# Split of the weight pool into a raw pool and a weights pool that is released and reopened at an offset late in the output projection, an offset ahead of the tail pool, and the adaLN bias loaded directly into its accumulator

A Trainium2 kernel in Tile, reviewed for correctness before it was run.

## The reference

~~~python
import jax, jax.numpy as jnp
from jax import lax
import numpy as np
D_MODEL = 2048
BATCH = 1
SEQ = 512
DEPTH = 1
CHUNK = 64
HG_HEADS = 8
HG_KDIM = 128
HG_VDIM = 128
HG_FDIM = HG_HEADS * HG_KDIM
HG_WIDTH = HG_HEADS * HG_VDIM
F_MIN = 1e-6
SA_HEADS = 16
SA_KV_LATENT = 256
SA_Q_RANK = 512
SA_V_DIM = 64
SA_WIDTH = SA_HEADS * SA_V_DIM
IDX_HEADS = 16
IDX_DIM = 64
TOPK_MAX = 256
Q_BLOCK = 128
MASK_VALUE = -1e30
D_FF = ((8 * D_MODEL + 3 * 256 - 1) // (3 * 256)) * 256
ALPHA = (2 * DEPTH) ** 0.25
BETA = (8 * DEPTH) ** -0.25
ADA_SCALE = 0.1
IN_SPLITS = (HG_FDIM, HG_FDIM, HG_WIDTH, HG_WIDTH, SA_Q_RANK, SA_KV_LATENT, IDX_DIM, IDX_HEADS, D_MODEL, D_MODEL)
D_IN = sum(IN_SPLITS)
HG_I_START = 2 * HG_FDIM
kernel_name = 'hybrid_hgrn2_dsa_deepnorm_encoder'
def _split_points(sizes):
    pts, acc = [], 0
    for s in sizes[:-1]:
        acc += s
        pts.append(acc)
    return pts
def layer_norm(x, g, b, eps=1e-5):
    xf = x.astype(jnp.float32)
    mu = jnp.mean(xf, -1, keepdims=True)
    var = jnp.mean(jnp.square(xf - mu), -1, keepdims=True)
    return ((xf - mu) * lax.rsqrt(var + eps)).astype(x.dtype) * g + b
def rms_norm(x, g, eps=1e-6):
    xf = x.astype(jnp.float32)
    return (xf * lax.rsqrt(jnp.mean(xf * xf, -1, keepdims=True) + eps)).astype(x.dtype) * g
def alibi_slopes(n):
    return jnp.exp2(-8.0 * (jnp.arange(n, dtype=jnp.float32) + 1.0) / n)
def hgrn_lower_bounds(lb_logits):
    p = jax.nn.softmax(lb_logits.astype(jnp.float32), axis=0)
    return jnp.cumsum(p, axis=0) - p[0:1]
def hgrn2_chunkwise(q, k, v, log_f):
    B, L, H, K = q.shape
    V = v.shape[-1]
    nc = L // CHUNK
    def to_chunks(t):
        return t.astype(jnp.float32).reshape(B, nc, CHUNK, H, t.shape[-1]).transpose(1, 0, 3, 2, 4)
    causal = jnp.tril(jnp.ones((CHUNK, CHUNK), bool))[:, :, None]
    def step(S, inp):
        qt, kt, vt, ft = inp
        b = jnp.cumsum(ft, axis=2)
        b_last = b[:, :, -1:, :]
        o_inter = jnp.einsum('bhtk,bhkv->bhtv', qt * jnp.exp(b), S)
        diff = b[:, :, :, None, :] - b[:, :, None, :, :]
        decay = jnp.where(causal, jnp.exp(jnp.where(causal, diff, 0.0)), 0.0)
        scores = jnp.einsum('bhtk,bhtsk,bhsk->bhts', qt, decay, kt)
        o_intra = jnp.einsum('bhts,bhsv->bhtv', scores, vt)
        S_new = jnp.exp(b_last[:, :, 0, :])[..., None] * S + jnp.einsum('bhsk,bhsv->bhkv', kt * jnp.exp(b_last - b), vt)
        return S_new, o_inter + o_intra
    S0 = jnp.zeros((B, H, K, V), jnp.float32)
    _, o = lax.scan(step, S0, (to_chunks(q), to_chunks(k), to_chunks(v), to_chunks(log_f)))
    return o.transpose(1, 0, 3, 2, 4).reshape(B, L, H, V)
def dsa_attention(q, c_kv, q_idx, k_idx, idx_w, slopes):
    B, L, H, C = q.shape
    n_sel = min(TOPK_MAX, L // 4)
    nblk = L // Q_BLOCK
    pos = jnp.arange(L)
    key_chunk = pos // CHUNK
    scale = C ** -0.5
    def blocks(t):
        return jnp.moveaxis(t.reshape(B, nblk, Q_BLOCK, *t.shape[2:]), 1, 0)
    def one_block(inp):
        qb, qib, wb, pb = inp
        q_chunk = pb // CHUNK
        isc = jax.nn.relu(jnp.einsum('bqhd,bsd->bqhs', qib, k_idx))
        isc = jnp.einsum('bqhs,bqh->bqs', isc, wb).astype(jnp.float32)
        admissible = key_chunk[None, :] <= q_chunk[:, None]
        isc = jnp.where(admissible[None], isc, MASK_VALUE)
        _, sel = lax.top_k(isc, n_sel)
        kv = jax.vmap(lambda t, i: t[i])(c_kv, sel)
        valid = (sel // CHUNK) <= q_chunk[None, :, None]
        dist = jnp.abs(pb[None, :, None] - sel).astype(jnp.float32)
        s = jnp.einsum('bqhc,bqkc->bqhk', qb, kv).astype(jnp.float32) * scale
        s = s - slopes[None, None, :, None] * dist[:, :, None, :]
        s = jnp.where(valid[:, :, None, :], s, MASK_VALUE)
        p = jax.nn.softmax(s, axis=-1).astype(kv.dtype)
        return jnp.einsum('bqhk,bqkc->bqhc', p, kv)
    o = lax.map(one_block, (blocks(q), blocks(q_idx), blocks(idx_w), pos.reshape(nblk, Q_BLOCK)))
    return jnp.moveaxis(o, 0, 1).reshape(B, L, H, C)
def mixer_sublayer(h, lb, slopes, w_in, g_hg, w_pa, g_cq, g_ckv, w_uq, w_iq, w_uv, w_pb, w_out):
    B, L, _ = h.shape
    proj = h @ w_in
    q_a, f_a, i_a, g_a, c_q, c_kv, k_idx, idx_w, gate_a, gate_b = jnp.split(proj, _split_points(IN_SPLITS), axis=-1)
    heads = lambda t: t.reshape(B, L, HG_HEADS, -1)
    lb_h = lb.reshape(HG_HEADS, HG_KDIM)
    f = lb_h + (1.0 - lb_h) * jax.nn.sigmoid(heads(f_a).astype(jnp.float32))
    log_f = jnp.log(jnp.clip(f, F_MIN, 1.0))
    k_a = 1.0 - f
    o_a = hgrn2_chunkwise(heads(q_a), k_a, heads(i_a), log_f).astype(h.dtype)
    y_a = (rms_norm(o_a, g_hg.reshape(HG_HEADS, HG_VDIM)) * jax.nn.silu(heads(g_a))).reshape(B, L, HG_WIDTH)
    c_q = rms_norm(c_q, g_cq)
    q_b = (c_q @ w_uq).reshape(B, L, SA_HEADS, SA_KV_LATENT)
    c_kv = rms_norm(c_kv, g_ckv)
    q_idx = (c_q @ w_iq).reshape(B, L, IDX_HEADS, IDX_DIM)
    idx_w = idx_w * (IDX_HEADS ** -0.5 * IDX_DIM ** -0.5)
    o_b = dsa_attention(q_b, c_kv, q_idx, k_idx, idx_w, slopes)
    y_b = jnp.einsum('blhc,hcv->blhv', o_b, w_uv).reshape(B, L, SA_WIDTH)
    merged = jax.nn.sigmoid(gate_a) * (y_a @ w_pa) + jax.nn.sigmoid(gate_b) * (y_b @ w_pb)
    return merged @ w_out
def swiglu(h, w_gate, w_up, w_down):
    return (jax.nn.silu(h @ w_gate) * (h @ w_up)) @ w_down
def setup_inputs(seed: int = 0) -> dict:
    key = jax.random.key(seed)
    ks = jax.random.split(key, 22)
    nrm = lambda k, shape, s: jax.random.normal(k, shape, jnp.float32) * s
    gain = lambda k, shape: 1.0 + 0.02 * jax.random.normal(k, shape, jnp.float32)
    col_scale = jnp.ones((D_IN,), jnp.float32).at[HG_I_START:HG_I_START + HG_WIDTH].set(BETA)
    return {
        'x': nrm(ks[0], (BATCH, SEQ, D_MODEL), 1.0),
        'c': nrm(ks[1], (BATCH, D_MODEL), 1.0),
        'w_ada': nrm(ks[2], (DEPTH, D_MODEL, 6 * D_MODEL), ADA_SCALE * D_MODEL ** -0.5),
        'b_ada': nrm(ks[3], (DEPTH, 6 * D_MODEL), 0.01),
        'w_in': nrm(ks[4], (DEPTH, D_MODEL, D_IN), D_MODEL ** -0.5) * col_scale,
        'lb_logits': nrm(ks[5], (DEPTH, HG_FDIM), 0.5),
        'g_hg': gain(ks[6], (DEPTH, HG_WIDTH)),
        'w_pa': nrm(ks[7], (DEPTH, HG_WIDTH, D_MODEL), HG_WIDTH ** -0.5),
        'g_cq': gain(ks[8], (DEPTH, SA_Q_RANK)),
        'g_ckv': gain(ks[9], (DEPTH, SA_KV_LATENT)),
        'w_uq': nrm(ks[10], (DEPTH, SA_Q_RANK, SA_HEADS * SA_KV_LATENT), SA_Q_RANK ** -0.5),
        'w_iq': nrm(ks[11], (DEPTH, SA_Q_RANK, IDX_HEADS * IDX_DIM), SA_Q_RANK ** -0.5),
        'w_uv': nrm(ks[12], (DEPTH, SA_HEADS, SA_KV_LATENT, SA_V_DIM), BETA * SA_KV_LATENT ** -0.5),
        'w_pb': nrm(ks[13], (DEPTH, SA_WIDTH, D_MODEL), SA_WIDTH ** -0.5),
        'w_out': nrm(ks[14], (DEPTH, D_MODEL, D_MODEL), BETA * D_MODEL ** -0.5),
        'ln1_g': gain(ks[15], (DEPTH, D_MODEL)),
        'ln1_b': nrm(ks[16], (DEPTH, D_MODEL), 0.01),
        'w_gate': nrm(ks[17], (DEPTH, D_MODEL, D_FF), D_MODEL ** -0.5),
        'w_up': nrm(ks[18], (DEPTH, D_MODEL, D_FF), BETA * D_MODEL ** -0.5),
        'w_down': nrm(ks[19], (DEPTH, D_FF, D_MODEL), BETA * D_FF ** -0.5),
        'ln2_g': gain(ks[20], (DEPTH, D_MODEL)),
        'ln2_b': nrm(ks[21], (DEPTH, D_MODEL), 0.01),
    }
def reference(x, c, w_ada, b_ada, w_in, lb_logits, g_hg, w_pa, g_cq, g_ckv, w_uq, w_iq, w_uv, w_pb, w_out, ln1_g, ln1_b, w_gate, w_up, w_down, ln2_g, ln2_b):
    lbs = hgrn_lower_bounds(lb_logits)
    slopes = alibi_slopes(SA_HEADS)
    cond = jax.nn.silu(c)
    for l in range(DEPTH):
        mod = (cond @ w_ada[l] + b_ada[l])[:, None, :]
        sh_m, sc_m, gt_m, sh_f, sc_f, gt_f = jnp.split(mod, 6, axis=-1)
        h = x * (1.0 + sc_m) + sh_m
        y = mixer_sublayer(h, lbs[l], slopes, w_in[l], g_hg[l], w_pa[l], g_cq[l], g_ckv[l], w_uq[l], w_iq[l], w_uv[l], w_pb[l], w_out[l])
        x = layer_norm(ALPHA * x + (1.0 + gt_m) * y, ln1_g[l], ln1_b[l])
        h = x * (1.0 + sc_f) + sh_f
        y = swiglu(h, w_gate[l], w_up[l], w_down[l])
        x = layer_norm(ALPHA * x + (1.0 + gt_f) * y, ln2_g[l], ln2_b[l])
    return x
_drawn_inputs = setup_inputs
def setup_inputs(seed=0):
    import zlib
    import numpy as np
    out = dict(_drawn_inputs(seed))
    spreads = {}
    factors = {'b_ada': 4.862,
     'g_hg': 31.037,
     'g_cq': 6.17,
     'g_ckv': 8.0,
     'ln1_g': 2.703,
     'ln1_b': 5.713,
     'ln2_g': 8.242,
     'ln2_b': 15.888}
    for name, (base, spread) in spreads.items():
        noise = np.random.default_rng([zlib.crc32(name.encode()), seed]).standard_normal(out[name].shape)
        drawn = base * np.exp(spread * noise) if base else spread * noise
        out[name] = __import__('jax').numpy.asarray(drawn.astype(out[name].dtype))
    for name, factor in factors.items():
        out[name] = (out[name] * factor).astype(out[name].dtype)
    return out
~~~

## The kernel before

This version passed the check below.

Parts that the change does not touch are left out, as marked.

~~~python
import math
from contextlib import ExitStack
import concourse.bass as bass
import concourse.tile as tile
from concourse import mybir
from concourse._compat import with_exitstack
FT = mybir.dt.float32
FR = mybir.dt.float32r
U8 = mybir.dt.uint8
AF = mybir.ActivationFunctionType
OP = mybir.AluOpType
P = 128
D = 2048
T = 512
NT = T // P
KD = D // P
DEPTH = 1
CHUNK = 64
HGH = 8
QR = 512
KVL = 256
SAH = 16
SAV = 64
IDH = 16
IDD = 64
DFF = 5632
NF = DFF // P
NSEL = 128
F_MIN = 1e-6
ALPHA = (2 * DEPTH) ** 0.25
C_CQ, C_KI = 4096, 4864
C_GA, C_GB = 4944, 6992
WA = QR + KVL
NEG = -1e30
TAKEN = -3e38
FAR = 1e33
NRAW = 5
NW = 4
NHEAP = 38
NSTAY = 15
NPRE = 4
NSMALL = 14
PART = 4
NPART = NF // PART
EARLY = {3 + h + 4 * i: ("e", h, 4 * i) for i in range(4) for h in range(4) if h + 4 * i < 13}
EARLY[1] = ("v", 0, 0)
LATE = {h - 1: ("e", h, 12) for h in (1, 2, 3)}
AHEAD = 4
OUT_STAY = (0, 1, 2, 3)
def first_keys():
# ... lines 51 to 71 left out
    stay = [("out", 3, i) for i in OUT_STAY]
    for c in range(4):
        for i in range(8):
            ks += [("out", c, i)] * (("out", c, i) not in ks)
            if c in (1, 2) and i % 4 == 3:
                ks.append(stay.pop(0))
    return ks
def down_keys():
    def down(n):
        return [("down", f, c) for c in range(4) for f in (2 * n, 2 * n + NP2)]
    ks = [k for n in range(NPART - 1) for k in down(n)]
    stay = [k for k in down(NPART - 1) if k[2]]
    for k in down(NPART - 2)[1::2]:
        ks.insert(ks.index(k) + 1, stay.pop(0))
    return ks + [k for k in down(NPART - 1) if not k[2]] + stay
SEVEN = ("p1", "q7", "r6", "p2", "q5", "q4", "p3")
DOWN_SEVEN = ("p1", "q7", "r6", "q5", "p3", "p2", "q4")
NP2 = NF // 2
def block_keys():
    return [(kind, f, i) for f in range(NF) for kind in ("gate", "up") for i in range(2)]
def stream_keys():
    return first_keys() + block_keys() + down_keys()
@with_exitstack
def layer_kernel(ctx, tc, ws, wa, wada, xt, x, cin, bada, lbl, ghg, gcq, gckv, ln1c, lnrow, ident, lvm, dist, out):
    nc = tc.nc
    mmul = nc.tensor.matmul
    cp = ctx.enter_context(tc.tile_pool(name="const", bufs=1))
    wp = ctx.enter_context(tc.tile_pool(name="weights", bufs=NW))
    bp = ctx.enter_context(tc.tile_pool(name="big", bufs=8))
    hp = tc.alloc_tile_pool(name="heap", bufs=NHEAP, side="right")
    pp = ctx.enter_context(tc.tile_pool(name="psum", bufs=8, space=bass.MemoryType.PSUM))
    dp = ctx.enter_context(tc.tile_pool(name="dram", bufs=1, space=bass.MemoryType.DRAM))
    ctx.enter_context(tc.manual_schedule())
    def heap(name, dt=FT, w=T):
        return hp.tile([P, w], dt, name=name, tag="h")
    def passing(name, dt=FT):
        return xp.tile([P, 4, T], dt, name=name, tag="x")
    def big(name, dt=FR):
        return bp.tile([P, 4, T], dt, name=name, tag="big")
    def bank(name):
        return pp.tile([P, T], FT, name=name, tag="ps")
    id_t = cp.tile([P, P], FT, name="id_t")
    one_t = cp.tile([P, P], FT, name="one_t")
    lvm_t = cp.tile([P, 7, 256], U8, name="lvm_t")
    idm_t = cp.tile([P, T], U8, name="idm_t")
    bada_t = cp.tile([P, 96], FT, name="bada_t")
    ada = cp.tile([P, 96], FT, name="ada")
    ada1 = cp.tile([P, 96], FT, name="ada1")
    lb_t = cp.tile([P, DEPTH, HGH], FT, name="lb_t")
    ghg_t = cp.tile([P, HGH], FT, name="ghg_t")
    gcq_t = cp.tile([P, QR // P], FT, name="gcq_t")
    gckv_t = cp.tile([P, KVL // P], FT, name="gckv_t")
    ln1c_t = cp.tile([P, 2, KD], FT, name="ln1c_t")
    eps6 = cp.tile([P, 1], FT, name="eps6")
    eps5 = cp.tile([P, 1], FT, name="eps5")
    idxw = cp.tile([P, NT, IDH], FT, name="idxw")
    lbc = cp.tile([P, HGH], FT, name="lbc")
    lb1 = cp.tile([P, HGH], FT, name="lb1")
    cond = cp.tile([P, D], FT, name="cond", tag="row")
    nc.sync.dma_start(cond[:1], cin)
    nc.scalar.dma_start(bada_t, bada)
    nc.gpsimd.memset(one_t, 1.0)
    nc.gpsimd.memset(eps6, 1e-6)
    nc.gpsimd.memset(eps5, 1e-5)
    spread = [bank(f"cond{i}") for i in range(4)]
    for i in range(4):
        mmul(spread[i], one_t[:1], cond[:1, i * T:(i + 1) * T], start=True, stop=True)
    for i in range(4):
        nc.scalar.activation(cond[:, i * T:(i + 1) * T], spread[i], AF.Silu)
    for n in range(28):
        mmul(spread[n % 4][:, :P], one_t, one_t, start=True, stop=True)
    del spread
    class Side:
        def __init__(self):
            self.lanes = []
            self.count = 0
        def add(self, lane, gen):
            while len(self.lanes) <= lane:
                self.lanes.append([])
            self.lanes[lane].append(gen)
        def step(self):
            for lane in self.lanes:
                while lane:
                    try:
                        next(lane[0])
                        break
                    except StopIteration:
                        lane.pop(0)
        def drain(self, lane):
            while self.lanes[lane]:
                try:
                    next(self.lanes[lane][0])
                except StopIteration:
                    self.lanes[lane].pop(0)
    side = Side()
    def mm(*a, **k):
        mmul(*a, **k)
        side.count += 1
        if side.count % 12 == 0:
            W.split_to(W.due)
            side.step()
    def mm3(ps, ahi, alo, bhi, blo, first, last, f=None, **k):
        f = f or mm
        f(ps, ahi, bhi, start=first, stop=False, **k)
        f(ps, ahi, blo, start=False, stop=False, **k)
        f(ps, alo, bhi, start=False, stop=last, **k)
    def ada_dot(raw, j, n, parts):
        init = bada_t[:, j:j + 1] if n == 0 else ada[:, j:j + 1]
        w = D // parts
        nc.vector.tensor_tensor_reduce(raw, raw, cond[:, n * w:n * w + w], scale=1.0, scalar=init,
                                       op0=OP.mult, op1=OP.add, accum_out=ada[:, j:j + 1])
    keys = first_keys()
    at_row = {k: n for n, k in enumerate(stream_keys())}
    ada_rest = [(j, half) for blk in (2, 4, 3, 5) for j in range(blk * 16, blk * 16 + 16) for half in range(2)]
    first_ada = keys.index(("v", 0, 2))
    entries = []
    for k in range(KD):
        parts = 1 if 0 < k < 12 else 4
        dots = [("a", j, n, parts) for n in range(parts) for j in (16 + k, k)]
        if k:
            entries += dots + [("x", k), ("A", k)]
        else:
            entries += dots[:-2] + [("A", k), ("x", k)] + dots[-2:]
        if k in EARLY:
            entries.append(("w", keys.index(EARLY[k])))
    for i in range(len(EARLY), len(keys)):
        entries.append(("w", i))
        if i >= first_ada and ada_rest:
            entries.append(("a",) + ada_rest.pop(0) + (2,))
            if keys[i][0] in ("ga", "gb") and keys[i][1] >= 6 and ada_rest:
                entries.append(("a",) + ada_rest.pop(0) + (2,))
    assert not ada_rest
    place_of = {e: n for n, e in enumerate(entries)}
    def split(src, hi, lo, engine=nc.vector):
        nc.scalar.activation(hi, src, AF.Copy)
        engine.tensor_sub(lo, src, hi.bitcast(FT))
    class Stream:
        def __init__(self, keys, entries):
            self.keys, self.entries = keys, entries
            self.place_of = {e: n for n, e in enumerate(entries)}
            self.raw = {}
            self.ready = {}
            self.ndma = 0
# ... lines 215 to 217 left out
            self.cuts = {}
            self.scale = {}
            self.held = {}
        def room(self, kind):
            if kind[0] == "a" and kind[3] == 1:
                return "big", 6 - 2 * (kind[1] % KD // 4)
            if kind[0] == "a" and kind[3] == 4:
                return "heap", NSMALL
            if kind[0] == "x":
                return "xk", 4
            return "raw", NRAW
        def load_to(self, e):
            while self.ndma < len(self.entries):
                kind = self.entries[self.ndma]
                pool, most = self.room(kind)
                if self.ndma >= e and sum(self.room(self.entries[n])[0] == pool for n in self.raw) >= most:
                    break
                if pool == "big":
# ... lines 236 to 238 left out
                else:
                    r = wp.tile([P, 1024], FT, name="raw", tag="raw", bufs=NRAW)
# ... lines 241 to 246 left out
                else:
                    w = D // kind[3]
                    nc.sync.dma_start(r, wada[kind[1]][:, kind[2] * w:kind[2] * w + w])
                self.raw[self.ndma] = r
                self.ndma += 1
        def round_to(self, goal):
            while self.nhi <= min(goal, len(self.entries) - 1):
# ... lines 254 to 256 left out
                if kind[0] == "a":
                    ada_dot(self.raw.pop(e), *kind[1:])
                elif kind[0] == "x":
                    self.ready[kind] = self.raw.pop(e)
                else:
                    r = self.raw[e]
                    key = self.keys[kind[1]] if kind[0] == "w" else kind
                    if key[0] in self.scale:
                        self.scale[key[0]](r, key)
                    place = self.held.get(key, self.pair)
                    dst = place()
                    n = WA if kind[0] == "A" else 1024
                    if isinstance(dst, list):
                        cuts = [(r[:, i * T:i * T + T], hi, lo) for i, (hi, lo) in enumerate(dst)]
                    else:
                        cuts = [(r[:, :n], dst[0][:, :n], dst[1][:, :n])]
                    for src, hi, lo in cuts:
                        nc.scalar.activation(hi, src, AF.Copy)
                    self.cuts[e] = cuts
                    self.ready[kind] = dst
                self.nhi += 1
                self.load_to(0)
        def split_to(self, goal):
            self.round_to(goal)
            while self.nlo <= min(goal, len(self.entries) - 1):
                e = self.nlo
                for src, hi, lo in self.cuts.pop(e, ()):
                    nc.vector.tensor_sub(lo, src, hi.bitcast(FT))
                self.raw.pop(e, None)
                self.nlo += 1
                self.load_to(0)
        def pair(self):
            return (wp.tile([P, 1024], FR, name="whi", tag="whi"), wp.tile([P, 1024], FR, name="wlo", tag="wlo"))
        def get(self, *key, ahead=2):
            at = self.place_of["w", self.keys.index(key)]
            goals = [at]
            for e in range(at + 1, len(self.entries)):
                if len(goals) > ahead:
                    break
                if self.entries[e][0] == "w" and self.keys[self.entries[e][1]] not in self.held:
                    goals.append(e)
            if len(goals) <= ahead and not any(e[0] == "w" and self.keys[e[1]] not in self.held for e in self.entries[at + 1:]):
                goals.append(len(self.entries) - 1)
            self.round_to(goals[-1])
            self.split_to(at)
            self.due = goals[-1]
            return self.ready.pop(self.entries[at])
    W = Stream(keys, entries)
    hT_hi, hT_lo = [], []
    def hh(k):
        return hT_hi[k // 4][:, k % 4], hT_lo[k // 4][:, k % 4]
    acc = [bank(f"a{i}") for i in range(6)]
    early = {}
    for dst, src in ((id_t, ident), (lb_t, lbl), (ghg_t, ghg), (gcq_t, gcq), (gckv_t, gckv), (ln1c_t, ln1c)):
        nc.gpsimd.dma_start(dst, src)
    late = []
    def keep(key, ps):
        if key not in early:
            early[key] = heap("early")
            nc.scalar.activation(early[key], ps, AF.Copy)
# ... lines 317 to 321 left out
    def early_heads(h, k0, ahead):
        whi, wlo = W.get("e", h, k0, ahead=ahead)
        for i, g in enumerate("qf"):
            ps = bank("early")
            for kk in range(4):
                w = slice((i * 4 + kk) * P, (i * 4 + kk) * P + P)
                mm3(ps, whi[:, w], wlo[:, w], *hh(k0 + kk), kk == 0, kk == 3)
            late.append(((g, h), ps))
    lbm, lbs = lbc, lb1
    lbe = cp.tile([P, DEPTH, HGH], FT, name="lbe")
# ... lines 332 to 348 left out
    for k in range(KD):
# ... lines 350 to 356 left out
        if k == 10:
            for w in range(4):
                nc.gpsimd.tensor_copy(lvm_t[:, :, w * 64:w * 64 + 64], lvf[w // 2].rearrange("p (l n) -> p l n", l=7))
                nc.gpsimd.tensor_copy(idm_t[:, w * P:w * P + P], id_t)
            del lvf
        nc.vector.tensor_scalar_add(ada1[:, 16 + k:17 + k], ada[:, 16 + k:17 + k], 1.0)
        W.split_to(place_of["A", k])
        whi, wlo = W.ready.pop(("A", k))
        hk = W.ready.pop(("x", k))
        hi, lo = hh(k)
        nc.scalar.activation(hk, hk, AF.Identity, scale=ada1[:, 16 + k:17 + k], bias=ada[:, k:k + 1])
        nc.scalar.activation(hi, hk, AF.Copy)
        half = (place_of["x", min(k + 1, KD - 1)] + place_of["A", k] + (k in EARLY)) // 2 + (k == 0)
        W.round_to(half)
        nc.vector.tensor_sub(lo, hk, hi.bitcast(FT))
        for n in range(6):
            mm3(acc[n], whi[:, n * P:(n + 1) * P], wlo[:, n * P:(n + 1) * P], hi, lo, k == 0, k == KD - 1)
        keep_late()
        if k == 1:
# ... lines 376 to 378 left out
        if k == KD - 1:
            raws = [heap(f"c{i}") for i in range(6)]
            for i in range(0, 6, 2):
                nc.scalar.activation(raws[i], acc[i], AF.Copy)
                nc.vector.tensor_copy(raws[i + 1], acc[i + 1])
            del acc
        if k in (1, 2):
            for t in (2 * k - 2, 2 * k - 1):
# ... lines 387 to 395 left out
    d_cq = dp.tile([6, P, T], FT, name="d_cq")
    cq_hi = [heap(f"cqhi{i}", FR) for i in range(4)]
    cq_lo = [heap(f"cqlo{i}", FR) for i in range(4)]
    def rms_side():
        for idx, g, n in (((0, 1, 2, 3), gcq_t, QR), ((4, 5), gckv_t, KVL)):
# ... lines 401 to 410 left out
            rs = heap("rs")
            nc.scalar.activation(rs, ps, AF.Sqrt, scale=1.0 / n, bias=eps6)
            nc.vector.reciprocal(rs, rs)
            yield
            for i in idx:
# ... lines 416 to 420 left out
                yield
    side.add(0, rms_side())
    def bounds_side():
        for _ in range(12):
            yield
        lower_bounds()
    side.add(1, bounds_side())
    isc = {1: heap("isc1", w=256), 2: heap("isc2", w=384), 3: heap("isc3")}
    far = {}
    kx_hi, kx_lo = heap("kxhi", FR), heap("kxlo", FR)
    def key_side(t):
        h = slice(0, IDD)
# ... lines 433 to 441 left out
        nc.scalar.activation(idxw, ps[:, :NT * IDH].rearrange("p (t h) -> p t h", h=IDH), AF.Copy,
                             scale=IDH ** -0.5 * IDD ** -0.5)
    def index_queries(ps, h):
        lo = heap("qilo", FR)
        x = [heap("qi", FR) for e in range(2)]
        half = [slice(0, IDD), slice(IDD, P)]
        for e, s in enumerate(half):
            nc.scalar.activation(x[e][s], ps[s], AF.Copy)
        for e, s in enumerate(half):
            nc.vector.tensor_sub(lo[s], ps[s], x[e][s].bitcast(FT))
            nc.gpsimd.dma_start(x[e][half[1 - e]].bitcast(FT), lo[s].bitcast(FT))
            side.add(1, score_side(h + e, x[e]))
    def score_side(head, x):
        if head % 2 == 0:
# ... lines 456 to 476 left out
    m8 = cp.tile([P, 8], FT, name="m8")
    def topk_side():
# ... lines 479 to 501 left out
        isc.clear()
    def wide_part(banks, kind, grp, i, k0=0):
        whi, wlo = W.get(kind, grp, i)
        for kk in range(2):
            k = 2 * i + kk
            hi, lo = hh(k)
            for t in range(NT):
                s = slice(t * P, (t + 1) * P)
                w = slice(kk * T, kk * T + T)
                mm3(banks[t], hi[:, s], lo[:, s], whi[:, w], wlo[:, w], 2 * i + kk == k0, k == KD - 1)
    def wide_out(banks, kind):
        res = []
        def out():
            while banks:
                ps = banks.pop(0)
                r = heap(f"{kind}{len(res)}")
                if kind == "v":
# ... lines 519 to 523 left out
                yield
        side.add(2, out())
        return res
    def narrow(kind, j):
        ps = bank(kind)
        for i in range(2):
            whi, wlo = W.get(kind, j, i)
            for kk in range(8):
                k = 8 * i + kk
                w = slice(kk * P, kk * P + P)
                mm3(ps, whi[:, w], wlo[:, w], *hh(k), k == 0, k == KD - 1)
        return ps
    def plus(res, ps, part):
# ... lines 537 to 545 left out
    plus(t, narrow("ki", 0), None)
    side.add(0, key_side(t))
    gb_ = [bank(f"g{t}") for t in range(NT)]
    for p in range(4):
        whi, wlo = W.get("iq", p)
        for n in range(2):
            ps = bank("qidx")
            for k in range(4):
                w = slice(n * T + k * P, n * T + k * P + P)
                mm3(ps, whi[:, w], wlo[:, w], cq_hi[k], cq_lo[k], k == 0, k == 3)
            index_queries(ps, 4 * p + 2 * n)
        for e in range(2):
            wide_part(gb_, "g", 0, 2 * p + e)
    gs = {0: wide_out(gb_, "g")}
    del vb, gb_
    side.add(1, topk_side())
    d_ya = dp.tile([HGH, P, T], FT, name="d_ya")
    def hgrn_side(h, q, F, v, g):
# ... lines 564 to 566 left out
        nc.gpsimd.memset(G, 1.0)
        nc.scalar.activation(F, F, AF.Identity, scale=lb1[:, h:h + 1], bias=lbc[:, h:h + 1])
        nc.scalar.activation(kt, F, AF.Copy, scale=-1.0, bias=1.0)
        nc.vector.tensor_scalar(F, F, F_MIN, 1.0, op0=OP.max, op1=OP.min)
        yield
# ... lines 572 to 617 left out
        S = heap("S")
# ... lines 619 to 649 left out
    d_gate = dp.tile([2, KD, P, T], FT, name="d_gate")
# ... lines 651 to 657 left out
    for h in range(HGH):
# ... lines 659 to 677 left out
        if h < 4:
            F = early.pop(("f", h))
            nc.scalar.activation(F, F, AF.Sigmoid)
        else:
            F = heap("F")
# ... lines 683 to 700 left out
    for j in range(4, KD):
        if j == 12:
# ... lines 703 to 705 left out
            first = cp.tile([P, 8, 2, P], FT, name="first", tag="row")
# ... lines 707 to 826 left out
    def sum_jobs(groups):
        for g in groups:
            for i in range(1, 5):
                d_sum[g, f"S{i}"] = dp.tile([P, 1040], FT, name="sum_%s_%d" % ("_".join(map(str, g)), i))[:, :1024]
# ... lines 831 to 840 left out
    for h in range(SAH):
# ... lines 842 to 845 left out
        if h == SAH - 1:
            del cqn_hi, cqn_lo
            ylo = [big(f"yalo{i}") for i in range(2)]
            for n in range(HGH):
# ... lines 850 to 861 left out
    for n in range(HGH):
        ya_hi.append(heap(f"yahi{n}", FR))
        ya_lo.append(ylo[n // 4][:, n % 4])
        split(yar[n], ya_hi[n], ya_lo[n])
        yar[n] = None
    next(last)
    del last
    far.clear()
    del ckv_hi, ckv_lo
    at_values(SAH - 2)
    def yb_side():
        for _ in range(7):
            yb_split()
            yield
    side.add(0, yb_side())
    for j in range(2):
        pas[j] = branch("pa", j, ya_hi, ya_lo)
    at_transpose(SAH - 1)
    pas[2] = branch("pa", 2, ya_hi, ya_lo)
    at_values(SAH - 1)
    side.drain(0)
    yb_split()
    pas[3] = branch("pa", 3, ya_hi, ya_lo)
    del vv
    d_row = dp.tile([2, KD, P], FT, name="d_row")
    for n, blk in enumerate((2, 5)):
        cols = slice(blk * 16, blk * 16 + 16)
        nc.vector.tensor_scalar_add(ada1[:, cols], ada[:, cols], 1.0)
        ps = bank("grow")
        nc.tensor.transpose(ps[:KD, :P], ada1[:, cols], id_t)
# ... lines 892 to 894 left out
    def gate_row(n, name):
        r = cp.tile([P, D], FT, name=name, tag="row")
        nc.gpsimd.dma_start(r, d_row[n].rearrange("k p -> (k p)").rearrange("(o d) -> o d", o=1).to_broadcast([P, D]))
        return r
    gtm = gate_row(0, "gtm")
    colA = cp.tile([P, KD], FT, name="colA")
    colB = cp.tile([P, KD], FT, name="colB")
    nc.vector.tensor_scalar_add(ada1[:, 64:80], ada[:, 64:80], 1.0)
    nc.vector.tensor_mul(colA, ln1c_t[:, 0], ada1[:, 64:80])
    nc.vector.tensor_mul(colB, ln1c_t[:, 1], ada1[:, 64:80])
    nc.vector.tensor_add(colB, colB, ada[:, 48:64])
    def scaled(gate):
        def f(r, key):
# ... lines 908 to 911 left out
        return f
    W.scale["out"] = scaled(gtm)
    def hold_out():
        w = passing("wo", FR)
        return [(w[:, 0], w[:, 1]), (w[:, 2], w[:, 3])]
    for i in OUT_STAY:
        W.held["out", 3, i] = hold_out
    m_hi, m_lo = [], []
    for j in range(KD):
# ... lines 921 to 930 left out
        else:
            ya_hi, ya_lo, ylo = [], [], []
    del yb_hi, yb_lo, sa, sb
    hp.release()
    hp = ctx.enter_context(tc.tile_pool(name="stay", bufs=NSTAY, side="right", reuse_waits="tile"))
    xp = tc.alloc_tile_pool(name="pass", bufs=6, side="right", reuse_waits="tile")
    st1 = [cp.tile([P, 24], FT, name=f"st{t}", tag=f"st{t}") for t in range(NT)]
    d_z = dp.tile([NT, 4, P, T], FT, name="d_z")
    d_r = {(i, n): dp.tile([P, 2, 2 * P], FT, name=f"d_{i}_{n}") for i in SEVEN for n in range(NP2 // 2)}
    mv1, zt, hraw, second = {}, {}, {}, []
    def ln_scale(st, name):
        mv = cp.tile([P, 8], FT, name=name, tag=name, bufs=4)
# ... lines 943 to 949 left out
    def first_raws():
        row = cp.tile([P, D], FT, name="h2row", tag="row")
        return [row[:, c * T:c * T + T] for c in range(4)]
    def finish1(t):
# ... lines 954 to 956 left out
        for c in (2, 3, 0, 1):
            if t == NT - 1 and c < 2:
                nc.scalar.activation(z[:, c], z[:, c], AF.Identity, scale=mv[:, 3:4], bias=mv[:, 4:5])
            else:
                nc.vector.tensor_scalar(z[:, c], z[:, c], mv[:, 0:1], mv[:, 3:4], op0=OP.subtract, op1=OP.mult)
# ... lines 962 to 966 left out
        for pair in (2, 0):
# ... lines 968 to 973 left out
            for c, ps in bs:
                h2 = hraw[t, c] = raws[c] if raws else second[0][:, c - 2] if second and c >= 2 else heap("h2")
                for k in range(4):
                    n = 4 * c + k
                    a, b = h2[:, k * P:k * P + P], ps[:, k * P:k * P + P]
                    nc.scalar.activation(a, b, AF.Identity, scale=colA[:, n:n + 1], bias=colB[:, n:n + 1])
                if t < 2 or c >= 2:
                    v = h2.rearrange("p (k q) -> p k q", k=4)
# ... lines 982 to 989 left out
    def block_sums():
        for i in ("R7", "R6", "R5", "R4"):
            raw = {}
            for t in (0, 1):
                for c in range(2):
                    h11, h12, h21, h22 = (hraw.get(at) for at in ((t, c), (t + 2, c), (t, c + 2), (t + 2, c + 2)))
                    if i == "R7":
                        raw[t, c] = h22
                        nc.vector.tensor_sub(h22, h12, h22)
                    elif i == "R6":
                        raw[t, c] = h22
                        nc.vector.tensor_sub(h22, h22, h11)
                    elif i == "R5":
                        raw[t, c] = h12
                        nc.vector.tensor_sub(h12, h11, h12)
                        del hraw[t, c], hraw[t + 2, c]
                    else:
                        raw[t, c] = h21
                        nc.vector.tensor_add(h21, h21, h22)
                        del hraw[t, c + 2], hraw[t + 2, c + 2]
                    del h11, h12, h21, h22
            if i == "R4":
                second.clear()
            if i != "R5":
                sums[i] = [passing(f"{i}_{c}", FR) for c in range(2)]
            for t, c in list(raw):
                s = slice(t * P, t * P + P)
                s2 = slice(t * P + 2 * P, t * P + 3 * P)
                if i == "R5":
                    put(raw.pop((t, c)), m_hi[c][:, :, s2], m_lo[c][:, :, s2])
                else:
                    put(raw.pop((t, c)), sums[i][c][:, :, s], sums[i][c][:, :, s2])
                yield
    def mh(k):
# ... lines 1024 to 1028 left out
    def out_mm(ps, t, i, w, first, last):
        for kk in range(2):
            hi, lo = mh(2 * i + kk)
            s = slice(t * P, t * P + P)
            mm3(ps, hi[:, s], lo[:, s], *piece(w, kk), first and kk == 0, last and kk == 1)
    class Unit:
        def __init__(self, group, i, at=0):
# ... lines 1036 to 1056 left out
    OF = {"p1": "11", "q7": "S3", "r6": "S2", "p2": "12", "q5": "S1", "q4": "22", "p3": "S4"}
    def new_raw():
        return wp.tile([P, 1024], FT, name="raw", tag="raw", bufs=NRAW)
    def fetch_behind(step):
        for group, what in fetch.pop(step, ()):
            if what == "12":
                row = cp.tile([P, D], FT, name="wrow", tag="row")
# ... lines 1064 to 1082 left out
    def prepare(step):
# ... lines 1084 to 1088 left out
        if r is None:
# ... lines 1090 to 1092 left out
            if u.i not in ("p1", "p2"):
                del raws[g, OF[u.i]]
        u.pair = u.place() if hasattr(u, "place") else W.pair()
        if isinstance(u.pair, list):
# ... lines 1097 to 1100 left out
    for c in range(4):
        if c < 3:
            xs = passing("x")
            for t in range(NT):
                xin_load(xs[:, t], t, c)
            banks = [bank(f"y{t}") for t in range(NT)]
            for i in range(8):
                w = W.get("out", c, i)
                more(1)
                for t in range(NT):
                    out_mm(banks[t], t, i, w, i == 0, i == 7)
        else:
            wl = {i: W.get("out", c, i, ahead=min(2, 7 - i)) for i in range(4)}
        for t in range(NT):
            if c == 3:
                ps = bank("y3")
                z = zt[t] = passing("z")
                for n in range(3):
                    nc.gpsimd.dma_start(z[:, n], d_z[t, n])
                z = z[:, 3]
                xin_load(z, t, c)
                order = [4, 5, 6, 7, 0, 1, 2, 3] if t == NT - 1 else range(8)
                if t == NT - 1:
                    fetch_behind(-1)
                for n, i in enumerate(order):
                    if i not in wl:
                        wl[i] = W.get("out", c, i, ahead=min(2, 7 - i))
                    out_mm(ps, t, i, wl[i], n == 0, n == 7)
                    if t == NT - 1 and n in (3, 4, 5):
                        del wl[n + 1]
                        prepare(n - 3)
            else:
                ps, z = banks[t], xs[:, t]
            nc.vector.scalar_tensor_tensor(z, z, ALPHA, ps, op0=OP.mult, op1=OP.add)
            nc.vector.bn_stats(st1[t][:, c * 6:c * 6 + 6], z)
            nc.gpsimd.dma_start(d_z[t, c], z)
            if c == 3:
                side.add(t, finish1(t))
    side.add(NT - 1, block_sums())
    del banks, xs, wl, w, ps, z, gtm
    W.scale.clear()
    def factor(i, k):
        if i[0] == "p":
            c, cols = k // 4 + 2 * (i != "p1"), slice(0, 2 * P) if i != "p3" else slice(2 * P, T)
        elif i == "q5":
            c, cols = k // 4, slice(2 * P, T)
        else:
            s = sums["R" + i[1]][k // 4][:, k % 4]
            return s[:, :2 * P], s[:, 2 * P:]
        return m_hi[c][:, k % 4, cols], m_lo[c][:, k % 4, cols]
    H = 2 * P
    acc, tmp, act, acc_copy = {}, {}, {}, []
    pace = cp.tile([P, 1], FT, name="pace")
    CHAIN = {"p1": "V", "r6": "V", "q5": "V", "p3": "V", "q7": "Y", "q4": "Y", "p2": "A"}
    FRESH = ("p1", "q7", "p2")
    DONE = ("p3", "q4", "p2")
    def gu_product(u):
        n = u.group[1]
        i, name, fresh = u.i, CHAIN[u.i], u.i in FRESH
        if i == "p3" and n < NPRE:
            name, fresh = "B", True
        if fresh:
            acc[n, name] = bank(name)
        ps = acc[n, name][:, :H]
        whi, wlo = u.pair
        for k in range(8):
            w = slice(k * P, k * P + P)
            mm3(ps, whi[:, w], wlo[:, w], *factor(i, k), fresh and k == 0, k == 7, f=mmul, skip_group_check=True)
            if n < NPRE and (k == 7 or k == 3 and i in ("p1", "p2") and n < 2):
                side.step()
    def gu_use(u):
        n, i = u.group[1], u.i
        p, up = n // 2, n % 2
        t = tmp.setdefault(n, {})
        if i == "p3" and n < NPRE:
            t["b"] = t.pop("e2") if up else act[p][:, H:]
            nc.scalar.activation(t["b"], acc.pop((n, "B"))[:, :H], AF.Copy)
# ... lines 1178 to 1199 left out
        elif i == "q5":
# ... lines 1201 to 1205 left out
            if n < NPRE:
                nc.vector.tensor_add(t["b"], t["b"], vq)
                del acc[n, "V"]
        elif i == "q4":
            c = t.pop("c")
# ... lines 1211 to 1220 left out
        if i in DONE:
            del acc[n, CHAIN[i]]
    def last_block(p, up, c12):
        if up:
# ... lines 1225 to 1245 left out
    def factor_tiles(i, n):
        r = facts[i, n]
        facts[i, n] = (small("fhi", FR), small("flo", FR))
        split(r, *facts[i, n])
    def dn_mm(u, t):
        (_, n, cc), i = u.group, u.i
        hi, lo = facts[i, n]
        at = CHAIN[i], cc, t
        fresh = n == 0 and i in FRESH + ("q4",)
        if fresh:
            acc[at] = bank(f"dn{CHAIN[i]}")
        for k in range(2):
            s = slice(k * H + t * P, k * H + t * P + P)
            mm3(acc[at], hi[:, s], lo[:, s], *piece(u.pair, k), fresh and k == 0,
                n == NP2 // 2 - 1 and k == 1, f=mmul, skip_group_check=True)
    def dn_product(u):
        for t in range(2):
            dn_mm(u, t)
            side.step()
    def dn_use(u):
        (_, n, cc), i = u.group, u.i
        if cc == 1:
            del facts[i, n]
        if n < NP2 // 2 - 1:
            return
        for t in range(2):
# ... lines 1272 to 1288 left out
            if i in ("q7", "p3", "p2"):
                del acc[CHAIN[i], cc, t]
            del ps
    ends, gtf = [], []
    done = {}
# ... lines 1294 to 1325 left out
    st2 = [cp.tile([P, 24], FT, name=f"sf{t}", tag=f"st{t}") for t in range(NT)]
# ... lines 1327 to 1340 left out
    def end_side():
# ... lines 1342 to 1360 left out
        for t in (2, 3):
            mv = ln_scale(st2[t], "mv2")
            for c in range(4):
                for _ in norm(t, c, mv):
                    yield
                yield
        del part["Y"], part["R"]
        for n in range(4):
            while not ends:
# ... lines 1370 to 1373 left out
    KEEP = 8
# ... lines 1375 to 1377 left out
    def keep_small():
        return [(small("wkhi", FR), small("wklo", FR)) for k in range(2)]
    for n, u in enumerate(steps[len(steps) - KEEP:]):
        u.place = keep_small if n < 2 else keep_big
    for step in range(len(steps)):
# ... lines 1383 to 1386 left out
        for ahead, do in ((4, factor_tiles), (8, factor_load)):
            if step + ahead < len(steps):
                v = steps[step + ahead]
                if v.group[0] == "dn" and v.group[2] == 0:
                    do(v.i, v.group[1])
        last = step >= len(steps) - KEEP
        if u.group[0] == "gu":
            gu_product(u)
            gu_use(u)
        elif not last:
            dn_product(u)
            dn_use(u)
        add_behind(step)
        if not last:
            u.pair = None
        if step == 4 * NPRE + 2:
            for t in range(NT):
                side.drain(t)
            assert not hraw
        if u.group[0] == "gu" and u.group[1] >= NPRE and u.i in ("q7", "q5"):
            nc.gpsimd.tensor_copy(pace, acc_copy[0])
            more(1)
        if step == nsteps - 1:
            del m_hi, m_lo
            mh = None
            sums.clear()
            xp.release()
            yp = ctx.enter_context(tc.tile_pool(name="tail", bufs=24, side="right", reuse_waits="tile"))
            small = lambda name, dt=FT: yp.tile([P, T], dt, name=name, tag="y")
            for i in "EYVR":
                part[i] = big(i, FT)
            side.add(0, base_side())
            side.add(1, end_side())
    side.drain(0)
    side.drain(1)
    assert not jobs and not ends
    for t in range(2):
        for cc in range(2):
            for u in steps[len(steps) - KEEP:]:
                if u.group[2] == cc:
                    dn_mm(u, t)
            y, v = acc.pop(("Y", cc, t)), part["V"][:, 2 * cc + t]
            nc.vector.tensor_mul(y, y, gtf[0][:, (cc + 2) * T:(cc + 3) * T])
            nc.vector.tensor_add(y, y, v)
            nc.vector.bn_stats(st2[t][:, (cc + 2) * 6:(cc + 3) * 6], y)
            done[t, cc + 2] = y
        mv = ln_scale(st2[t], "mv2")
        ys = {c: done.pop((t, c)) for c in range(4)}
        g, b = rows2
        z = ys[0]
        nc.scalar.activation(z, z, AF.Identity, scale=mv[:, 3:4], bias=mv[:, 4:5])
        for c in (1, 2, 3):
            y = bank("n1") if c == 1 else ys[c]
            nc.vector.scalar_tensor_tensor(y, ys[c], mv[:, 0:1], g[c], op0=OP.subtract, op1=OP.mult)
            if c == 1:
# ... lines 1442 to 1455 left out
def _layout(inputs):
# ... lines 1457 to 1510 left out
    return {
# ... lines 1512 to 1516 left out
        "cin": a["c"].reshape(1, D),
        "bada": cols(a["b_ada"][0]),
        "lbl": np.ascontiguousarray(a["lb_logits"].reshape(DEPTH, HGH, P).transpose(2, 0, 1)),
        "ghg": cols(a["g_hg"][0]),
# ... lines 1521 to 1528 left out
def kernel(**inputs):
# ... lines 1530 to 1534 left out
    args = [nc.dram_tensor(k, list(v.shape), mybir.dt.from_np(v.dtype), kind="ExternalInput").ap() for k, v in arrays.items()]
    args.append(nc.dram_tensor("out_0_dram", [T, D], FT, kind="ExternalOutput").ap())
# ... lines 1537 to 1541 left out
~~~

## The change

The rounded weight pairs get a pool of their own, `weights`, on top of the left stack. It can be released once the last streamed `out` weights are consumed and reopened as `weights2` for the feed-forward part, with waits taken tile by tile. A 64-byte pad pool stands in front of `weights2` and another in front of `tail`, so the new tiles start at shifted addresses. The space for the pads comes from dropping `bada_t`: the bias is loaded into `ada`, and every partial dot accumulates there in place.

~~~diff
--- before.py
+++ after.py
@@ -95,10 +95,11 @@
 def layer_kernel(ctx, tc, ws, wa, wada, xt, x, cin, bada, lbl, ghg, gcq, gckv, ln1c, lnrow, ident, lvm, dist, out):
     nc = tc.nc
     mmul = nc.tensor.matmul
     cp = ctx.enter_context(tc.tile_pool(name="const", bufs=1))
-    wp = ctx.enter_context(tc.tile_pool(name="weights", bufs=NW))
+    wp = ctx.enter_context(tc.tile_pool(name="raw", bufs=NRAW))
     bp = ctx.enter_context(tc.tile_pool(name="big", bufs=8))
+    wq = [tc.alloc_tile_pool(name="weights", bufs=NW)]
     hp = tc.alloc_tile_pool(name="heap", bufs=NHEAP, side="right")
     pp = ctx.enter_context(tc.tile_pool(name="psum", bufs=8, space=bass.MemoryType.PSUM))
     dp = ctx.enter_context(tc.tile_pool(name="dram", bufs=1, space=bass.MemoryType.DRAM))
     ctx.enter_context(tc.manual_schedule())
@@ -113,9 +114,8 @@
     id_t = cp.tile([P, P], FT, name="id_t")
     one_t = cp.tile([P, P], FT, name="one_t")
     lvm_t = cp.tile([P, 7, 256], U8, name="lvm_t")
     idm_t = cp.tile([P, T], U8, name="idm_t")
-    bada_t = cp.tile([P, 96], FT, name="bada_t")
     ada = cp.tile([P, 96], FT, name="ada")
     ada1 = cp.tile([P, 96], FT, name="ada1")
     lb_t = cp.tile([P, DEPTH, HGH], FT, name="lb_t")
     ghg_t = cp.tile([P, HGH], FT, name="ghg_t")
@@ -128,9 +128,9 @@
     lbc = cp.tile([P, HGH], FT, name="lbc")
     lb1 = cp.tile([P, HGH], FT, name="lb1")
     cond = cp.tile([P, D], FT, name="cond", tag="row")
     nc.sync.dma_start(cond[:1], cin)
-    nc.scalar.dma_start(bada_t, bada)
+    nc.scalar.dma_start(ada, bada)
     nc.gpsimd.memset(one_t, 1.0)
     nc.gpsimd.memset(eps6, 1e-6)
     nc.gpsimd.memset(eps5, 1e-5)
     spread = [bank(f"cond{i}") for i in range(4)]
@@ -175,11 +175,10 @@
         f(ps, ahi, bhi, start=first, stop=False, **k)
         f(ps, ahi, blo, start=False, stop=False, **k)
         f(ps, alo, bhi, start=False, stop=last, **k)
     def ada_dot(raw, j, n, parts):
-        init = bada_t[:, j:j + 1] if n == 0 else ada[:, j:j + 1]
         w = D // parts
-        nc.vector.tensor_tensor_reduce(raw, raw, cond[:, n * w:n * w + w], scale=1.0, scalar=init,
+        nc.vector.tensor_tensor_reduce(raw, raw, cond[:, n * w:n * w + w], scale=1.0, scalar=ada[:, j:j + 1],
                                        op0=OP.mult, op1=OP.add, accum_out=ada[:, j:j + 1])
     keys = first_keys()
     at_row = {k: n for n, k in enumerate(stream_keys())}
     ada_rest = [(j, half) for blk in (2, 4, 3, 5) for j in range(blk * 16, blk * 16 + 16) for half in range(2)]
@@ -285,9 +284,9 @@
                 self.raw.pop(e, None)
                 self.nlo += 1
                 self.load_to(0)
         def pair(self):
-            return (wp.tile([P, 1024], FR, name="whi", tag="whi"), wp.tile([P, 1024], FR, name="wlo", tag="wlo"))
+            return tuple(wq[0].tile([P, 1024], FR, name=n, tag=n) for n in ("whi", "wlo"))
         def get(self, *key, ahead=2):
             at = self.place_of["w", self.keys.index(key)]
             goals = [at]
             for e in range(at + 1, len(self.entries)):
@@ -1125,10 +1124,17 @@
                 for n, i in enumerate(order):
                     if i not in wl:
                         wl[i] = W.get("out", c, i, ahead=min(2, 7 - i))
                     out_mm(ps, t, i, wl[i], n == 0, n == 7)
+                    if t == NT - 1 and n == 3:
+                        for k in range(4, 8):
+                            del wl[k]
+                        del w
+                        wq[0].release()
+                        shift = ctx.enter_context(tc.tile_pool(name="shift", bufs=1))
+                        shift.tile([P, 16], FT, name="shift")
+                        wq[0] = ctx.enter_context(tc.tile_pool(name="weights2", bufs=NW, reuse_waits="tile"))
                     if t == NT - 1 and n in (3, 4, 5):
-                        del wl[n + 1]
                         prepare(n - 3)
             else:
                 ps, z = banks[t], xs[:, t]
             nc.vector.scalar_tensor_tensor(z, z, ALPHA, ps, op0=OP.mult, op1=OP.add)
@@ -1136,9 +1142,9 @@
             nc.gpsimd.dma_start(d_z[t, c], z)
             if c == 3:
                 side.add(t, finish1(t))
     side.add(NT - 1, block_sums())
-    del banks, xs, wl, w, ps, z, gtm
+    del banks, xs, wl, ps, z, gtm
     W.scale.clear()
     def factor(i, k):
         if i[0] == "p":
             c, cols = k // 4 + 2 * (i != "p1"), slice(0, 2 * P) if i != "p3" else slice(2 * P, T)
@@ -1410,8 +1416,10 @@
             del m_hi, m_lo
             mh = None
             sums.clear()
             xp.release()
+            shift2 = ctx.enter_context(tc.tile_pool(name="shift2", bufs=1, side="right"))
+            shift2.tile([P, 16], FT, name="shift2")
             yp = ctx.enter_context(tc.tile_pool(name="tail", bufs=24, side="right", reuse_waits="tile"))
             small = lambda name, dt=FT: yp.tile([P, T], dt, name=name, tag="y")
             for i in "EYVR":
                 part[i] = big(i, FT)
~~~

## The check

The check is the build for the chip, then a run in the instruction-level simulator with its race detector on. The run must end, and the outputs must be finite and agree with the reference within bounds. The ways it can end:

A. it passes
B. a data race: two accesses to the same memory (SBUF, PSUM or DRAM) that nothing orders, a PSUM bank conflict among them
C. a semaphore race: a wait that different increments can meet, or an increment or clear that is not ordered with a wait and can change what the wait sees
D. deadlock or hang: instructions wait on each other for ever, whether the build finds the cycle, the simulator stops, or the run times out
E. NaN or inf turns up in an output or on the way
F. wrong values: finite, but they differ from the reference by more than the check allows
G. a read of memory that was never written or still holds another tile's data, or an access out of bounds
H. the build refuses the kernel: no space, an operand or instruction that the hardware rules do not allow, or a check of the builder such as low-precision accumulation
I. the chip stops the program with an error

## The review, before the run

**Bias in `ada`.** `nc.scalar.dma_start(ada, bada)` now writes all 96 columns. Each `ada_dot` reads and rewrites `ada[:, j:j + 1]`. The first partial dot of a column finds the bias, and later ones find the running sum, which is the form already used for `n > 0`. The readers (`ada1`, the biases of `hk`, `colB`) keep their places after the dots. The DMA to Vector dependency is tracked as it was for `bada_t`. Safe.

**Stack order.** The left side holds `const`, `raw`, `big`, `weights`. `weights` is on top at `wq[0].release()`, unless an omitted line opens another left pool. `shift` and `weights2` then enter `ctx` and leave in reverse order. On the right, `xp.release()` precedes `shift2` and `tail`, above `stay`. Safe.

**Space.** Per partition:
- raw: 5 × 4 KiB = 20 KiB.
- weights: 2 × 4 × 4 KiB = 32 KiB.
- big: 8 × 8 KiB = 64 KiB.
- stay plus pass, or stay plus tail: 30 + 48 = 78 KiB.

That is 194 KiB beside `const`, which is near 14 KB. The Trainium skill's SBUF page gives about 208 KiB usable, so the margin is some hundreds of bytes at most. The two pads cost 64 bytes each and `bada_t` returned 384, so the new peak is 256 bytes lower. Safe.

**Are all weight pairs finished at the release?** In the last row block the order is 4, 5, 6, 7, 0, 1, 2, 3. After `n == 3` every matmul on `wl[4..7]` has been issued. `wl[0..3]` came from `hold_out`, so they live in `pass`. The stream ends at `("out", 3, 7)`. Its `get` has `ahead=0` and ran at `t == 0`, so no rounded pair waits in `W.ready` and no cut in `W.cuts`. `prepare(0)` follows the reopening and `pair()` reads `wq[0]` late, so no new pair can come from the dead pool. The next out blocks `i = 0..3` are still in `wl`. Safe.

**Slots.** `weights2` again has 4 pairs. `prepare` takes three by `n == 5`, as before. First writes on Scalar and Vector wait only for instructions already earlier in program order, so there is no cycle.

**Straddling addresses.** With the 64-byte offset a new `whi` slot covers most of one old slot and the first 64 bytes of the next. At the `whi`/`wlo` seam a Scalar write can land on a former `wlo`. The wait must cover both old tiles. `reuse_waits="tile"` has already served `pass` tiles of 8 KiB over heap tiles of 2 KiB, so one new tile waiting on several old ones is exercised. An overlap test by byte range also covers the shifted case. The same holds for `tail` slots crossing an 8 KiB `pass` boundary. The 64 bytes beyond the old regions lie in the free gap.

**Unwritten pads.** `shift.tile(...)` and `shift2.tile(...)` are never written or read, so no uninitialised read arises. The builder must accept a tile with no accessor. If it gave the pad no room, the new pool would simply be aligned.

**Live Python names.** `whi, wlo` from the `iq` loop may still be bound at the release. Names do not seem to hold slots here. In the old code `xs`, four held `wo` tiles, `z0` and `z1` would be seven tiles in six `pass` slots, yet it built. Likewise `w` plus `wl[4..7]` would be five pairs in four slots. A check inside `release()` for live tiles remains possible.

**Names.** `del w` runs once, and the later `del` list no longer names `w`. `for k in range(4, 8)` rebinds a free loop name only.

**Numerics.** Operands, order and accumulation groups are unchanged.

**Least trust:** the release and reopening of `weights` in mid-trace, with slots that straddle old tiles.

A 0.63, B 0.10, C 0.01, D 0.04, E 0.01, F 0.02, G 0.06, H 0.12, I 0.01

Forecast: A

## The result

The version passed the check.

## An earlier try

An earlier version of this change deadlocked:

~~~text
DeadlockException: Deadlock detected!
Tile act_12443 (needed by I-12444, InstTensorTensor from kernel.py::1206) is waiting for a slot of tag 'h' of pool 'stay' (bufs=14); all of that tag's slots are held by act_12226, e_12165, e_12373, e_12408, h2_11853, h2_11860, h2_11889, h2_11896, h2_11977, h2_11984, h2_12029, h2_12034, h2_12196, h2_12201.
Tile raw_12523 (needed by I-12524, InstDMACopy from kernel.py::1069) is waiting for a slot of tag 'raw' (without tag= or offset=, a tile's tag is its name) of pool 'raw' (bufs=5); all of that tag's slots are held by raw_12344, raw_12379, raw_12414, raw_12450, raw_12489.
If the tiles on a line above must be live at the same time, raise bufs= for their tag or give some of them another tag.
  line 1547, in kernel: with tile.TileContext(nc) as tc:
~~~

From that version to this one:

~~~diff
--- before.py
+++ after.py
@@ -31,19 +31,19 @@
 C_CQ, C_KI = 4096, 4864
 C_GA, C_GB = 4944, 6992
 WA = QR + KVL
 NEG = -1e30
 TAKEN = -3e38
 FAR = 1e33
 NRAW = 5
 NW = 4
 NHEAP = 38
-NSTAY = 14
+NSTAY = 15
 NPRE = 4
 NSMALL = 14
 PART = 4
 NPART = NF // PART
 EARLY = {3 + h + 4 * i: ("e", h, 4 * i) for i in range(4) for h in range(4) if h + 4 * i < 13}
 EARLY[1] = ("v", 0, 0)
 LATE = {h - 1: ("e", h, 12) for h in (1, 2, 3)}
 AHEAD = 4
 OUT_STAY = (0, 1, 2, 3)
@@ -109,34 +109,33 @@
         return xp.tile([P, 4, T], dt, name=name, tag="x")
     def big(name, dt=FR):
         return bp.tile([P, 4, T], dt, name=name, tag="big")
     def bank(name):
         return pp.tile([P, T], FT, name=name, tag="ps")
     id_t = cp.tile([P, P], FT, name="id_t")
     one_t = cp.tile([P, P], FT, name="one_t")
     lvm_t = cp.tile([P, 7, 256], U8, name="lvm_t")
     idm_t = cp.tile([P, T], U8, name="idm_t")
-    bada_t = cp.tile([P, 96], FT, name="bada_t")
     ada = cp.tile([P, 96], FT, name="ada")
     ada1 = cp.tile([P, 96], FT, name="ada1")
     lb_t = cp.tile([P, DEPTH, HGH], FT, name="lb_t")
     ghg_t = cp.tile([P, HGH], FT, name="ghg_t")
     gcq_t = cp.tile([P, QR // P], FT, name="gcq_t")
     gckv_t = cp.tile([P, KVL // P], FT, name="gckv_t")
     ln1c_t = cp.tile([P, 2, KD], FT, name="ln1c_t")
     eps6 = cp.tile([P, 1], FT, name="eps6")
     eps5 = cp.tile([P, 1], FT, name="eps5")
     idxw = cp.tile([P, NT, IDH], FT, name="idxw")
     lbc = cp.tile([P, HGH], FT, name="lbc")
     lb1 = cp.tile([P, HGH], FT, name="lb1")
     cond = cp.tile([P, D], FT, name="cond", tag="row")
     nc.sync.dma_start(cond[:1], cin)
-    nc.scalar.dma_start(bada_t, bada)
+    nc.scalar.dma_start(ada, bada)
     nc.gpsimd.memset(one_t, 1.0)
     nc.gpsimd.memset(eps6, 1e-6)
     nc.gpsimd.memset(eps5, 1e-5)
     spread = [bank(f"cond{i}") for i in range(4)]
     for i in range(4):
         mmul(spread[i], one_t[:1], cond[:1, i * T:(i + 1) * T], start=True, stop=True)
     for i in range(4):
         nc.scalar.activation(cond[:, i * T:(i + 1) * T], spread[i], AF.Silu)
     for n in range(28):
@@ -171,21 +170,20 @@
         if side.count % 12 == 0:
             W.split_to(W.due)
             side.step()
     def mm3(ps, ahi, alo, bhi, blo, first, last, f=None, **k):
         f = f or mm
         f(ps, ahi, bhi, start=first, stop=False, **k)
         f(ps, ahi, blo, start=False, stop=False, **k)
         f(ps, alo, bhi, start=False, stop=last, **k)
     def ada_dot(raw, j, n, parts):
-        init = bada_t[:, j:j + 1] if n == 0 else ada[:, j:j + 1]
         w = D // parts
-        nc.vector.tensor_tensor_reduce(raw, raw, cond[:, n * w:n * w + w], scale=1.0, scalar=init,
+        nc.vector.tensor_tensor_reduce(raw, raw, cond[:, n * w:n * w + w], scale=1.0, scalar=ada[:, j:j + 1],
                                        op0=OP.mult, op1=OP.add, accum_out=ada[:, j:j + 1])
     keys = first_keys()
     at_row = {k: n for n, k in enumerate(stream_keys())}
     ada_rest = [(j, half) for blk in (2, 4, 3, 5) for j in range(blk * 16, blk * 16 + 16) for half in range(2)]
     first_ada = keys.index(("v", 0, 2))
     entries = []
     for k in range(KD):
         parts = 1 if 0 < k < 12 else 4
         dots = [("a", j, n, parts) for n in range(parts) for j in (16 + k, k)]
~~~

## Which parts matter

Each of these was run through the same check:

- the change without its part at lines 1129 to 1130 (from `if t == NT - 1 and n in (3, 4, 5):`) of the kernel before: was refused by the build ("FailWithoutRetryException: tile pool 'weights' is still open when its TileContext ends; release it before the context ends (for a tc.tile(), call free() on the tile) /   line 1538, in kernel: with tile.TileContext(nc) as tc:")

## Why

**The `stay` slot count.** The earlier try decides this place. It had `NSTAY = 14` and stopped at build with a deadlock.

The waiter is tile `act_12443`, first written by I-12444. Adjusting line 1206 for the lines added and removed puts that write inside `gu_use`. All fourteen holders (one `act`, three `e`, ten `h2`) carry smaller numbers, so they come earlier in the code.

The `h2` tiles are filled in `finish1` and used up by `block_sums`, which advances through `side.step()` in `gu_product`. The likely reading is that the remaining `block_sums` steps stand behind I-12444 in code order. The waiter then needs a slot that only later code can free. Fourteen held plus one wanted makes fifteen, which is `NSTAY` in the passing version.

The second line of the tool text names a `raw` tile with a higher number than the waiter. It fits a consequence of the first wait, but nothing shown proves that.

**Space.** The bulk pools take 20 + 32 + 64 + 78 = 194 KiB per partition, and `const` is near 14 KB. The Trainium skill's SBUF page gives about 208 KiB usable. Two pads of `[P, 16]` FT cost 64 bytes each, and the dropped `bada_t` was 96 × 4 = 384 bytes. If both pads get their room, the peak falls by 256 bytes. Fifteen `stay` slots with `bada_t` kept and both pads was not run, so it is not shown that the pads would have failed to fit.

**The bias.** `nc.scalar.dma_start(ada, bada)` writes all 96 columns ahead of every dot in code order, and Tile tracks that dependency. Each dot has `scalar=ada[:, j:j + 1]` and `accum_out=ada[:, j:j + 1]`, so the bias enters once. Had the load not been moved to `ada`, the first dot of each column would have read unwritten memory, which the simulator fills with NaN (not run).

**Release of `weights`.** In the last row block the order is `[4, 5, 6, 7, 0, 1, 2, 3]`. When `n == 3` has been traced, every matmul on `wl[4]` to `wl[7]` precedes `wq[0].release()`. `wl[0]` to `wl[3]` come from `hold_out` and live in `pass`.

The last stream key is `("out", 3, 7)`, fetched with `ahead=0` at `t == 0`, so no rounded pair is left over. Releasing one trip earlier would have put the matmuls on `wl[7]` behind the release (not run).

`prepare(0)` stands after the reopening, and `pair()` reads `wq[0]` at the call. A pool bound once at definition would have been asked for tiles after its release (not run).

The run with the release block left out was refused: "tile pool 'weights' is still open when its TileContext ends". A pool from `alloc_tile_pool` must be released explicitly, so some release is required once `weights` is opened that way.

**Straddled bytes.** If the pad shifts `weights2` by 64 bytes, a new slot other than the last covers parts of two old ones. The accesses to be ordered are the old pairs' matmul reads and the new pair's Scalar and Vector writes. `reuse_waits="tile"` asks that those waits be taken tile by tile, and the race detector found nothing. The second pad does the same for `tail` over the old `pass` region.

**Not settled.** No run drops `reuse_waits`, either pad or `del w` on its own. Whether an unwritten pad really moves the addresses is not shown, nor whether a bound Python name would hold up `release()`.

## On a chip

No chip run is shown. One point is left open on both sides of the change: successive dots of one `ada` column pass a `[P, 1]` accumulator to a later Vector instruction as its scalar, and the Trainium skill's VectorE page reports stale reads of a `[P, 1]` `tensor_reduce` result used that way by the very next Vector instruction when nothing separates the two. Tile is meant to place that wait, but the emitted waits are not shown.

## The review in hindsight

The forecast was right. The deciding step was the section on whether all weight pairs are finished at the release. It counted the order 4, 5, 6, 7, 0, 1, 2, 3, placed `wl[0..3]` in `pass`, showed that no rounded pair was pending, and noted that `pair()` reads `wq[0]` late. Each point rests on a printed line.

The space section also held. It tied the dropped `bada_t` to the two pads, and the earlier try fits that: it kept `bada_t` and had one `stay` slot fewer.

Two things were thinner. The review priced `stay` in bytes but did not count how many of its slots are live at once, which is where the earlier try failed. That count was not needed here, because `NSTAY` is the same before and after the change and the diff touches no code of the `stay` tiles. It also did not say that `alloc_tile_pool` makes the release mandatory, as the run without that block shows. The pad's real effect on addresses was left as an "if", and the evidence still leaves it there.

## What to carry to other kernels

When a pool is opened with `alloc_tile_pool` instead of `enter_context`, check that some path releases it, that every use of its tiles is traced before the release, and that later allocations read the new pool; the build refuses a pool left open. When space is found for something new, do not take it from a slot count without counting live tiles: fourteen slots deadlocked where fifteen passed. Dropping a small constant tile can be the cheaper source of a few hundred bytes.
